# Two-layer hybrid of sparse attention, state-space scan and gated feed-forward

A Trainium2 kernel in Tile, and a series of changes to it. Each change is traced through the code, then its result is given.

The kernel runs two layers over 256 tokens of width 1024, with the residual `xT` kept feature-major in SBUF. Every fp32 weight chunk is loaded on the sync queue into one of five `raw` slots, then split by the scalar and vector engines into a high and a low float32r part, and each product with a weight block is three matmuls accumulated in PSUM. PSUM is used as eight one-bank tiles: four `acc`, two `sa` and two `sb`. `take()` hands out the weight chunks in order and also steps generators for norms, attention and scan, whose instructions are placed between the large matmuls. Dependencies are recorded from the tile accesses and turned into semaphore waits, and tiles of one tag share slots that are released after their last access.

## The inputs

The reference program's inputs, by name, type and shape:

~~~text
x: float32 [1, 256, 1024]
norm_mix_w: float32 [2, 1024]
w_in: float32 [2, 1024, 9320]
ssd_conv_w: float32 [2, 4, 3072]
ssd_conv_b: float32 [2, 3072]
ssd_dt_bias: float32 [2, 32]
ssd_a_log: float32 [2, 32]
ssd_d: float32 [2, 32]
ssd_norm_w: float32 [2, 2048]
w_proj_attn: float32 [2, 1024, 1024]
w_proj_ssd: float32 [2, 2048, 1024]
w_out: float32 [2, 1024, 1024]
norm_ffn_w: float32 [2, 1024]
ffn_w_up: float32 [2, 1024, 5632]
ffn_conv_w: float32 [2, 3, 5632]
ffn_conv_b: float32 [2, 5632]
ffn_w_down: float32 [2, 2816, 1024]
norm_final_w: float32 [1024]
~~~

## The kernel

This version passes the check below.

~~~python
from contextlib import ExitStack
import numpy as np
import concourse.bass as bass
import concourse.tile as tile
from concourse import mybir
from concourse._compat import with_exitstack
F32 = mybir.dt.float32
F32R = mybir.dt.float32r
I32 = mybir.dt.int32
AF = mybir.ActivationFunctionType
OP = mybir.AluOpType
AX = mybir.AxisListType
PSUM = bass.MemoryType.PSUM
DRAM = bass.MemoryType.DRAM
P = 128
L = 2
T = 256
D = 1024
KD = D // P
NH = 8
NF = 22
XT = 24
EPS = 1e-6
SCALE = 128 ** -0.5
FILL = -3.0e38
TAKEN = -3.4e38
BIG = 1.0e30
TOPK = 64
RAW_BUFS = 5
SPLIT_BUFS = 3
FIRST_PAIRS = 4
_SMALL = {}
_n = 0
for _name, _w in (("nmw", L * KD), ("nfw", L * KD), ("nlw", KD), ("cw", L * 4 * XT), ("cb", L * XT),
                  ("dsk", L * 16), ("snw", L * 16), ("fw", L * 3 * 2 * NF), ("fb", L * 2 * NF),
                  ("dtb", L * 32), ("alog", L * 32)):
    _SMALL[_name] = (_n, _w)
    _n += _w
SMALL_W = _n
EARLY_FFN = {2: (17, "z0", "z1"), 3: (14, "z2", "z3"), 0: (6, "s0", "s1"), 1: (1, "s2", "s3"),
             4: (12, "x0", "x1"), 5: (10, "x2", "x3"), 6: (3, "ths", "ths"), 7: (24, "Xt", "pT")}
EARLY_MIX = {2: (21, "big0", "big0"), 3: (16, "big1", "big1"), 4: (16, "hxh", "hxh"), 5: (14, "hxl", "hxl"),
             6: (13, "ths", "ths"), 7: (10, "Xt", "pT")}
EARLY_CONV = {6: (6, "x0", "x1")}
GATES = (2, 5, 7, 11, 14, 17, 20, 21)
ROPE_W = 16 * 2 + 16 * 2 + 8 * 2 + 8 * 2
@with_exitstack
def hybrid_kernel(ctx: ExitStack, tc: tile.TileContext, a: dict, out: bass.AP):
    nc = tc.nc
    const = ctx.enter_context(tc.tile_pool(name="const", bufs=1))
    wraw = ctx.enter_context(tc.tile_pool(name="wraw", bufs=RAW_BUFS))
    wsp = ctx.enter_context(tc.tile_pool(name="wsp", bufs=SPLIT_BUFS))
    act = ctx.enter_context(tc.tile_pool(name="act", bufs=1))
    tmp = ctx.enter_context(tc.tile_pool(name="tmp", bufs=2))
    psum = ctx.enter_context(tc.tile_pool(name="psum", bufs=2, space=PSUM))
    dram = ctx.enter_context(tc.tile_pool(name="dram", bufs=1, space=DRAM))
    def pst(tag, shape, bufs):
        t = psum.tile([P, 512], F32, name=tag, tag=tag, bufs=bufs)
        n = int(np.prod(shape[1:]))
        v = t[:shape[0], :n]
        if len(shape) == 3:
            v = v.rearrange("p (a b) -> p a b", a=shape[1])
        return v
    chunks, order, early = [], [], {}
    def add(src, b=8, c=128):
        order.append(len(chunks))
        chunks.append((src, b, c))
    def make_early(base, tiles):
        for e, (back, t0, t1) in tiles.items():
            early[base + e] = (t0, t1)
            if base > e:
                order.remove(base + e)
                order.insert(order.index(base - back) + 1, base + e)
    bases = []
    for l in range(L):
        bases.append(len(chunks))
        for c in range(2):
            for j in range(4):
                add(a["wi"][l, c, j], 2, 308)
        for c in range(3):
            for j in range(4):
                add(a["wq"][l, c, j], 2, 512)
        for i in range(24):
            add(a["wx"][l, i])
            if i in GATES:
                add(a["wgs"][l, GATES.index(i)])
        for n in range(8):
            if n == FIRST_PAIRS:
                for i in range(16):
                    add(a["wz"][l, i])
            add(a["wga"][l, n])
            add(a["wpa"][l, n])
        for j in range(8):
            add(a["wp1"][l, j])
        for n in range(4):
            add(a["wp2"][l, n, :, 0:8])
            add(a["wp2"][l, n, :, 8:16])
        for j in range(4):
            add(a["wo1"][l, j])
        for j in range(4):
            add(a["wo2"][l, j])
        for j in range(4):
            add(a["wu1"][l, j])
        for j in range(40):
            add(a["wu2"][l, j])
        for j in range(11):
            add(a["wd1"][l, j])
        for n in range(4):
            add(a["wd2"][l, n, :, 0:8])
            add(a["wd2"][l, n, :, 8:16])
            add(a["wd2"][l, n, :, 16:22], 6)
        make_early(len(chunks) - 12 - 11 - 44, EARLY_FFN)
    for base in bases:
        make_early(base, EARLY_MIX)
        make_early(base + 20, EARLY_CONV)
    st = {"cur": 0, "prep": 0, "dma": 0, "now": 0, "mm": None}
    lanes = {"norm": [], "attn": [], "scan": []}
    def side(lane, gen, delay):
        lanes[lane].append([st["now"] + delay, gen])
    def side_step(lane):
        q = lanes[lane]
        with tc.issue_after(st["mm"].ins):
            d = next(q[0][1], None)
        if d is None:
            q.pop(0)
        else:
            q[0][0] = st["now"] + d
    def side_steps():
        st["now"] += 1
        for lane, q in lanes.items():
            if q and q[0][0] <= st["now"]:
                side_step(lane)
    def finish(lane, left=0):
        while len(lanes[lane]) > left:
            side_step(lane)
    raws, splits = {}, {}
    def load_some():
        while st["dma"] < len(order) and st["dma"] < st["prep"] + RAW_BUFS:
            i = order[st["dma"]]
            src, b, c = chunks[i]
            r = wraw.tile([P, 8 * 128], F32, name="raw", tag="raw")
            nc.sync.dma_start(r[:, :b * c].rearrange("p (b c) -> p b c", b=b), src)
            raws[i] = r[:, :b * c]
            st["dma"] += 1
    def split_tiles(j):
        if j in early:
            t0, t1 = early[j]
            if t0 == t1:
                t = act.tile([P, 2, 8 * 128], F32R, name=f"e{t0}", tag=t0)
                return [t[:, 0], t[:, 1]]
            return [(tmp if t in ("Xt", "pT") else act).tile([P, 8 * 128], F32R, name=f"e{t}", tag=t, bufs=1)
                    for t in (t0, t1)]
        return [wsp.tile([P, 8 * 128], F32R, name=t, tag=t) for t in ("whi", "wlo")]
    def take():
        i = st["cur"]
        with tc.high_priority():
            load_some()
            while st["prep"] < len(order):
                j = order[st["prep"]]
                if j not in early and sum(k not in early for k in splits) == SPLIT_BUFS:
                    break
                src, b, c = chunks[j]
                hi, lo = (t[:, :b * c] for t in split_tiles(j))
                r = raws.pop(j)
                nc.scalar.copy(out=hi, in_=r)
                nc.vector.tensor_sub(lo, r, hi.bitcast(F32))
                splits[j] = [t.rearrange("p (b c) -> p b c", b=b) for t in (hi, lo)]
                st["prep"] += 1
                load_some()
        st["cur"] += 1
        if st["mm"] is not None:
            side_steps()
        return splits.pop(i)
    one = tmp.tile([P, P], F32, name="one", tag="sq", bufs=2)
    nc.vector.memset(one, 1.0)
    ones_r = const.tile([P, P], F32R, name="ones")
    nc.vector.tensor_copy(ones_r, one)
    ones = ones_r.bitcast(F32)
    warm = const.tile([P, 1], F32, name="warm")
    nc.scalar.activation(warm, ones[:, 0:1], AF.Exp)
    small = const.tile([P, SMALL_W], F32, name="small")
    nc.gpsimd.dma_start(small[:, :L * KD], a["small"][:, :L * KD])
    xT = act.tile([P, KD, T], F32, name="xT")
    with tc.high_priority():
        nc.sync.dma_start(xT[:, 0:1, :], a["x"][:, 0:1, :])
    nc.scalar.dma_start(xT[:, 1:2, :], a["x"][:, 1:2, :])
    nc.scalar.dma_start(xT[:, 2:5, :], a["x"][:, 2:5, :])
    nc.scalar.dma_start(xT[:, 5:8, :], a["x"][:, 5:8, :])
    nc.gpsimd.dma_start(small[:, L * KD:], a["small"][:, L * KD:])
    ident = const.tile([P, P], F32, name="ident")
    nc.gpsimd.dma_start(ident, a["ident"])
    tri = const.tile([P, P], F32, name="tri")
    nc.gpsimd.dma_start(tri, a["tri"])
    rope = const.tile([P, 2, ROPE_W], F32, name="rope")
    nc.gpsimd.dma_start(rope, a["rope"])
    cmask = const.tile([P, P], F32, name="cmask")
    nc.gpsimd.dma_start(cmask, a["cmask"])
    neg = const.tile([P, P], F32, name="neg")
    nc.vector.tensor_scalar(neg, cmask, -FILL, FILL, op0=OP.mult, op1=OP.add)
    def sm(name, l=None, n=None):
        o, w = _SMALL[name]
        v = small[:, o:o + w]
        if l is not None:
            v = v[:, l * (w // L):(l + 1) * (w // L)]
        return v
    half = const.tile([P, L * 5 * XT], F32, name="half")
    o0 = _SMALL["cw"][0]
    nc.vector.tensor_scalar(half, small[:, o0:o0 + L * 5 * XT], 0.5, None, op0=OP.mult)
    def cw(l, j, i):
        o = l * 4 * XT + j * XT + i
        return half[:, o:o + 1]
    def cb(l, i):
        o = L * 4 * XT + l * XT + i
        return half[:, o:o + 1]
    def fw(l, j, i):
        o = _SMALL["fw"][0] + l * 3 * 2 * NF + j * 2 * NF + i
        return small[:, o:o + 1]
    def fb(l, i):
        o = _SMALL["fb"][0] + l * 2 * NF + i
        return small[:, o:o + 1]
    def col(name, l, i):
        return sm(name, l)[:, i:i + 1]
    def rsqrt_col(src, n, scale, eps):
        m = tmp.tile([P, 8], F32, name="nm", tag="nm", bufs=2)[:, :n]
        y = tmp.tile([P, 8], F32, name="ny", tag="ny", bufs=3)[:, :n]
        t = tmp.tile([P, 8], F32, name="nt", tag="nt", bufs=2)[:, :n]
        nc.vector.tensor_scalar(m, src, scale, eps, op0=OP.mult, op1=OP.add)
        nc.vector.tensor_scalar(y.bitcast(I32), m.bitcast(I32), -0.5, float(0x5f3759df), op0=OP.mult, op1=OP.add)
        nc.vector.tensor_mul(t, y, y)
        nc.vector.tensor_mul(t, t, m)
        nc.vector.scalar_tensor_tensor(t, t, -10.0 / 3, t, op0=OP.add, op1=OP.mult)
        nc.vector.scalar_tensor_tensor(y, t, 5.0, y, op0=OP.add, op1=OP.mult)
        nc.vector.tensor_mul(t, y, y)
        nc.vector.scalar_tensor_tensor(t, t, -0.5 * 0.375 ** 3, m, op0=OP.mult, op1=OP.mult)
        nc.vector.scalar_tensor_tensor(y, t, 1.5 * 0.375, y, op0=OP.add, op1=OP.mult)
        return y
    def diagonal(cols):
        dg = tmp.tile([P, 2, 2, P], F32R, name="dg", tag="dg", bufs=1)
        for c in range(2):
            nc.scalar.activation(dg[:, 0, c, :], ident, AF.Copy, scale=cols[:, c:c + 1])
            nc.vector.scalar_tensor_tensor(dg[:, 1, c, :], ident, cols[:, c:c + 1], dg[:, 0, c, :].bitcast(F32),
                                           op0=OP.mult, op1=OP.subtract)
        return dg
    def row_of(dg, ptag, pbufs, tag):
        ps = pst(ptag, [P, T], pbufs)
        for i in range(2):
            nc.tensor.matmul(ps, ones_r, dg[:, i].rearrange("p a b -> p (a b)"), start=i == 0, stop=i == 1)
        r = tmp.tile([P, T], F32, name=tag, tag=tag, bufs=1)
        nc.scalar.copy(out=r, in_=ps)
        return r
    class Normed:
        def __init__(self, nw, split=True):
            self.nw = nw
            self.acc = tmp.tile([P, T], F32, name="ssq", tag="ssq", bufs=3)
            if split:
                self.h = [act.tile([P, 4, T], F32R, name=f"uh{i}", tag=t) for i, t in enumerate(("Bm", "Cm"))]
                self.l = [act.tile([P, 4, T], F32R, name=f"ul{i}", tag=t) for i, t in enumerate(("lg0", "lg1"))]
            else:
                self.xw = act.tile([P, KD, T], F32, name="xw", tag="hxh")
            self.split = split
        def hi(self, k):
            return self.h[k // 4][:, k % 4, :]
        def lo(self, k):
            return self.l[k // 4][:, k % 4, :]
        def ready(self, k):
            x = xT[:, k, :]
            if self.split:
                w = self.nw[:, k:k + 1]
                nc.scalar.activation(self.hi(k), x, AF.Copy, scale=w)
                nc.vector.scalar_tensor_tensor(self.lo(k), x, w, self.hi(k).bitcast(F32),
                                               op0=OP.mult, op1=OP.subtract)
            if k == 0:
                nc.scalar.activation(self.acc, x, AF.Square)
            else:
                sq = tmp.tile([P, T], F32, name="sq", tag="sq", bufs=2)
                nc.scalar.activation(sq, x, AF.Square)
                if k == KD - 1:
                    self.sq = sq
                else:
                    nc.gpsimd.tensor_add(self.acc, self.acc, sq)
            if not self.split:
                nc.scalar.activation(self.xw[:, k, :], x, AF.Copy, scale=self.nw[:, k:k + 1])
        def scaled(self):
            h = act.tile([P, KD, T], F32R, name="hxh", tag="hxh")
            l = act.tile([P, KD, T], F32R, name="hxl", tag="hxl")
            for k in range(KD):
                t = tmp.tile([P, T], F32, name="ht", tag="ct", bufs=3)
                nc.vector.scalar_tensor_tensor(t, xT[:, k, :], self.nw[:, k:k + 1], self.row, op0=OP.mult, op1=OP.mult)
                nc.scalar.copy(out=h[:, k, :], in_=t)
                nc.vector.tensor_sub(l[:, k, :], t, h[:, k, :].bitcast(F32))
            return (lambda k: h[:, k, :]), (lambda k: l[:, k, :])
        def factor(self):
            ps = pst("sb", [P, 2], 2)
            for c in range(2):
                for i, t in enumerate((self.acc, self.sq)):
                    nc.tensor.matmul(ps[:, c:c + 1], t[:, c * P:(c + 1) * P], ones[:, 0:1], start=i == 0, stop=i == 1)
            with tc.high_priority():
                self.cols = rsqrt_col(ps, 2, 1.0 / D, EPS)
                if not self.split:
                    return
                dg = diagonal(self.cols)
            yield 1
            self.row = row_of(dg, "sb", 2, "rrow")
    def acc_tile():
        return pst("acc", [P, T], 4)
    def feed(ps, w, hi, lo, ks, first, last):
        for j, k in enumerate(ks):
            f, e = first and j == 0, last and j == len(ks) - 1
            nc.tensor.matmul(ps, w[0][:, j, :], hi(k), start=f, stop=False)
            nc.tensor.matmul(ps, w[0][:, j, :], lo(k), start=False, stop=False)
            st["mm"] = nc.tensor.matmul(ps, w[1][:, j, :], hi(k), start=False, stop=e)
    def k_outer(n_pairs, hi, lo):
        pss = [acc_tile() for _ in range(4)]
        for j in range(n_pairs):
            wh, wl = take()
            wh = wh.rearrange("p (k n) c -> p k n c", k=2)
            wl = wl.rearrange("p (k n) c -> p k n c", k=2)
            for kk in range(2):
                for n in range(4):
                    feed(pss[n], (wh[:, kk, n:n + 1, :], wl[:, kk, n:n + 1, :]), hi, lo, [2 * j + kk],
                         j == 0 and kk == 0, j == n_pairs - 1 and kk == 1)
        return pss
    def n_outer(parts):
        ps = acc_tile()
        for i, (hi, lo, ks) in enumerate(parts):
            feed(ps, take(), hi, lo, ks, i == 0, i == len(parts) - 1)
        return ps
    nrm = Normed(sm("nmw", 0))
    for k in range(KD):
        nrm.ready(k)
    side("norm", nrm.factor(), 2)
    for l in range(L):
        tok = [act.tile([P, 8 * T], F32, name=f"big{t}", tag=f"big{t}")[:, :1856] for t in range(2)]
        V = [act.tile([P, T], F32, name=f"V{t}", tag=f"V{t}") for t in range(2)]
        wd = act.tile([P, 2, 40], F32, name="wd", tag="wd")
        def rotate(v, t, heads, dim, rot, o):
            h = rot // 2
            x = v.rearrange("p (h d) -> p h d", h=heads)
            cc = rope[:, t, o:o + rot][:, None, :].to_broadcast([P, heads, rot])
            sn = rope[:, t, o + rot:o + rot + h][:, None, :].to_broadcast([P, heads, h])
            sp = rope[:, t, o + rot + h:o + 2 * rot][:, None, :].to_broadcast([P, heads, h])
            r = tmp.tile([P, 160 * 2], F32, name="rot", tag="rot", bufs=2)[:, :heads * rot]
            r = r.rearrange("p (h d) -> p h d", h=heads)
            nc.vector.tensor_mul(r[:, :, 0:h], x[:, :, h:rot], sn)
            nc.vector.tensor_mul(r[:, :, h:rot], x[:, :, 0:h], sp)
            nc.vector.tensor_mul(x[:, :, 0:rot], x[:, :, 0:rot], cc)
            nc.vector.tensor_add(x[:, :, 0:rot], x[:, :, 0:rot], r)
        qiT = act.tile([P, 4, T], F32, name="qiT", tag="s0")
        kk4 = act.tile([P, 4, T], F32, name="kk4", tag="s1")
        kiT, kT = kk4[:, 0, :], kk4[:, 1:3, :]
        qT = [act.tile([P, 4, T], F32, name=f"qT{g}", tag=f"s{2 + g}") for g in range(2)]
        bias = [act.tile([P, (b + 1) * P], F32, name=f"bias{b}", tag=f"bias{b}") for b in range(2)]
        def index_stage():
            for t in range(2):
                s = slice(t * P, (t + 1) * P)
                rotate(tok[t][:, 0:576], t, 9, 64, 16, 64)
                kd = tmp.tile([P, 2, 64], F32, name="kd", tag="kd", bufs=1)
                nc.vector.tensor_copy(kd, tok[t][:, 512:576][:, None, :].to_broadcast([P, 2, 64]))
                yield 1
                ps = pst("sa", [P, 4, P], 2)
                for i in range(4):
                    nc.tensor.transpose(ps[:, i, :], tok[t][:, i * P:(i + 1) * P], ident)
                nc.scalar.copy(out=qiT[:, :, s], in_=ps)
                ps = pst("sa", [P, P], 2)
                nc.tensor.transpose(ps, kd.rearrange("p a b -> p (a b)"), ident)
                nc.scalar.copy(out=kiT[:, s], in_=ps)
            for b in range(2):
                yield 1
                yield from choose(b)
        def choose(b):
            qs = slice(b * P, (b + 1) * P)
            nk = (b + 1) * P
            dg = slice(b * P, nk)
            sc = tmp.tile([P, T], F32, name="sc", tag="sc", bufs=1)[:, :nk]
            for h in range(0, 8, 4):
                if h:
                    yield 1
                pss = [pst("sa", [P, 2, nk], 2) for _ in range(2)]
                for i in range(2):
                    for e in range(2):
                        hs = slice(e * 64, (e + 1) * 64)
                        nc.tensor.matmul(pss[e][:, i, :], qiT[hs, h // 2 + i, qs], kiT[hs, :nk], start=True, stop=True)
                for e in range(2):
                    rl = tmp.tile([P, 2 * T], F32, name="rl", tag="w2", bufs=2)[:, :2 * nk]
                    rl = rl.rearrange("p (a b) -> p a b", a=2)
                    nc.scalar.activation(rl, pss[e], AF.Relu)
                    for i in range(2):
                        hd = h + 2 * i + e
                        w = wd[:, b, hd:hd + 1]
                        if hd:
                            nc.vector.scalar_tensor_tensor(sc, rl[:, i, :], w, sc, op0=OP.mult, op1=OP.add)
                            continue
                        nc.vector.scalar_tensor_tensor(sc[:, dg], rl[:, i, dg], w, neg, op0=OP.mult, op1=OP.add)
                        if b:
                            nc.vector.tensor_scalar(sc[:, :P], rl[:, i, :P], w, None, op0=OP.mult)
            for i in range(TOPK // 8):
                m8 = tmp.tile([P, 8], F32, name="m8", tag="m8", bufs=2)
                nc.vector.max(out=m8, in_=sc)
                nc.vector.match_replace(out=sc, in_to_replace=m8, in_values=sc, imm_value=TAKEN)
            nc.vector.tensor_scalar(bias[b], sc, TAKEN, None, op0=OP.is_equal)
            nc.vector.tensor_mul(bias[b][:, dg], bias[b][:, dg], cmask)
            nc.vector.tensor_scalar(bias[b], bias[b], BIG, -BIG, op0=OP.mult, op1=OP.add)
        def heads_stage(o, n, dst):
            for t in range(2):
                rotate(tok[t][:, o:o + n * P], t, n, P, 32, 0)
            yield 1
            for t in range(2):
                ps = pst("sa", [P, n, P], 2)
                for i in range(n):
                    nc.tensor.transpose(ps[:, i, :], tok[t][:, o + i * P:o + (i + 1) * P], ident)
                nc.scalar.copy(out=dst[:, :, t * P:(t + 1) * P], in_=ps)
        dt = act.tile([P, 2, 32], F32, name="dt", tag="dt")
        dA = act.tile([P, 2, 32], F32, name="dA", tag="dA")
        Pc = act.tile([P, 2, 32], F32, name="Pc", tag="Pc")
        nP = act.tile([P, 2, 32], F32, name="nP", tag="nP")
        dec = act.tile([P, 32], F32, name="dec", tag="dec")
        prd = dram.tile([32, 2, P], F32, name=f"prd{l}")
        def decay_stage():
            def f64(tag):
                return tmp.tile([P, 2, 32], F32, name=tag, tag=tag, bufs=1)
            xd, u, z, z2, pl = f64("xd"), f64("u"), f64("z"), f64("z2"), f64("pl")
            ea = tmp.tile([P, 32], F32, name="ea", tag="ea", bufs=1)
            nc.scalar.activation(ea, sm("alog", l), AF.Exp)
            nc.vector.tensor_add(xd, wd[:, :, 8:40], sm("dtb", l)[:, None, :].to_broadcast([P, 2, 32]))
            nc.vector.scalar_tensor_tensor(u, xd, -1.0, xd, op0=OP.mult, op1=OP.min)
            nc.scalar.activation(u, u, AF.Exp)
            nc.vector.tensor_scalar(z, u, 2.0, None, op0=OP.add)
            nc.vector.reciprocal(z, z)
            nc.vector.tensor_mul(z, z, u)
            nc.vector.tensor_mul(z2, z, z)
            nc.vector.tensor_scalar(pl, z2, 2.0 / 17, None, op0=OP.mult)
            for n in range(15, 1, -2):
                nc.vector.scalar_tensor_tensor(pl, pl, 2.0 / n, z2, op0=OP.add, op1=OP.mult)
            nc.vector.scalar_tensor_tensor(pl, pl, 2.0, z, op0=OP.add, op1=OP.mult)
            nc.vector.scalar_tensor_tensor(dt, xd, 0.0, pl, op0=OP.max, op1=OP.add)
            nc.vector.tensor_mul(dA, dt, ea[:, None, :].to_broadcast([P, 2, 32]))
            yield 2
            ps = pst("sb", [P, 3, 32], 2)
            for c in range(2):
                nc.tensor.matmul(ps[:, c, :], tri, dA[:, c, :], start=True, stop=True)
            nc.tensor.matmul(ps[:, 2, :], ones, dA[:, 0, :], start=True, stop=True)
            nc.vector.tensor_copy(Pc, ps[:, 0:2, :])
            nc.vector.tensor_scalar(nP, Pc, -1.0, None, op0=OP.mult)
            nc.vector.tensor_sub(dec, Pc[:, 0, :], ps[:, 2, :])
            nc.scalar.activation(dec, dec, AF.Exp)
            ps = pst("sb", [32, 2, P], 2)
            for c in range(2):
                nc.tensor.matmul(ps[:, c, :], dA[:, c, :], tri, start=True, stop=True)
            pr = tmp.tile([32, 2, P], F32, name="pr", tag="rot", bufs=2)
            nc.scalar.copy(out=pr, in_=ps)
            nc.gpsimd.dma_start(prd, pr)
        for c in range(5):
            n = 308 if c < 2 else 512
            pss = [pst("acc", [P, n], 4) for _ in range(2)]
            for j in range(4):
                wh, wl = take()
                for kk in range(2):
                    k = 2 * j + kk
                    f, e = k == 0, k == KD - 1
                    for t in range(2):
                        s = slice(t * P, (t + 1) * P)
                        nc.tensor.matmul(pss[t], nrm.hi(k)[:, s], wh[:, kk, :], start=f, stop=False)
                        nc.tensor.matmul(pss[t], nrm.hi(k)[:, s], wl[:, kk, :], start=False, stop=False)
                        st["mm"] = nc.tensor.matmul(pss[t], nrm.lo(k)[:, s], wh[:, kk, :], start=False, stop=e)
            for t in range(2):
                r = nrm.cols[:, t:t + 1]
                if c == 0:
                    nc.scalar.activation(tok[t][:, 0:308], pss[t], AF.Copy, scale=r)
                elif c == 1:
                    nc.scalar.activation(tok[t][:, 308:576], pss[t][:, 0:268], AF.Copy, scale=r)
                    nc.scalar.activation(wd[:, t, :], pss[t][:, 268:308], AF.Copy, scale=r)
                elif c == 2:
                    nc.scalar.activation(tok[t][:, 1600:1856], pss[t][:, 0:256], AF.Copy, scale=r)
                    nc.scalar.activation(V[t], pss[t][:, 256:512], AF.Copy, scale=r)
                else:
                    o = 576 + (c - 3) * 512
                    nc.scalar.activation(tok[t][:, o:o + 512], pss[t], AF.Copy, scale=r)
            if c == 1:
                side("attn", index_stage(), 1)
                side("scan", decay_stage(), 1)
            elif c == 2:
                side("attn", heads_stage(1600, 2, kT), 1)
            elif c > 2:
                side("attn", heads_stage(576 + (c - 3) * 512, 4, qT[c - 3]), 1)
        finish("norm")
        hi, lo = nrm.scaled()
        aH = [act.tile([P, 4, T], F32R, name=f"aH{g}", tag=f"z{g}") for g in range(2)]
        aL = [act.tile([P, 4, T], F32R, name=f"aL{g}", tag=f"z{2 + g}") for g in range(2)]
        lgs, pTs = {}, {}
        def weights(b, g):
            qs, nk = slice(b * P, (b + 1) * P), (b + 1) * P
            lg = act.tile([P, 4 * T], F32, name="lg", tag=f"lg{g}")[:, :4 * nk]
            lg = lgs[b, g] = lg.rearrange("p (a b) -> p a b", a=4)
            mx = tmp.tile([P, 4], F32, name="mx", tag="mx", bufs=2)
            for h in range(0, 4, 2):
                ps = pst("sa", [P, 2, nk], 2)
                for e in range(2):
                    nc.tensor.matmul(ps[:, e, :], qT[g][:, h + e, qs], kT[:, g, :nk], start=True, stop=True)
                for e in range(2):
                    nc.vector.tensor_tensor_reduce(lg[:, h + e, :], ps[:, e, :], bias[b], scale=SCALE, scalar=FILL,
                                                   op0=OP.add, op1=OP.max, accum_out=mx[:, h + e:h + e + 1])
            nc.vector.tensor_scalar(mx, mx, -1.0, None, op0=OP.mult)
            su = tmp.tile([P, 4], F32, name="su", tag="su", bufs=2)
            for h in range(4):
                nc.scalar.activation(lg[:, h, :], lg[:, h, :], AF.Exp, bias=mx[:, h:h + 1],
                                     accum_out=su[:, h:h + 1])
            nc.vector.reciprocal(su, su)
            for h in range(4):
                nc.scalar.activation(lg[:, h, :], lg[:, h, :], AF.Copy, scale=su[:, h:h + 1])
        def weights_t(b, g):
            pT = pTs[b, g] = tmp.tile([P, 2, 4, P], F32, name="pT", tag="pT", bufs=1)
            for kt in range(b + 1):
                ps = pst("sa", [P, 4, P], 2)
                for h in range(4):
                    nc.tensor.transpose(ps[:, h, :], lgs[b, g][:, h, kt * P:(kt + 1) * P], ident)
                nc.scalar.copy(out=pT[:, kt], in_=ps)
        def values(b, g):
            qs = slice(b * P, (b + 1) * P)
            ps = pst("sa", [P, 4, P], 2)
            for kt in range(b + 1):
                nc.tensor.matmul(ps, V[kt][:, g * P:(g + 1) * P], pTs[b, g][:, kt], start=kt == 0, stop=kt == b)
            nc.scalar.copy(out=aH[g][:, :, qs], in_=ps)
            nc.vector.tensor_sub(aL[g][:, :, qs], ps, aH[g][:, :, qs].bitcast(F32))
        def attention():
            weights(0, 0)
            yield 2
            weights(0, 1)
            yield 2
            weights_t(0, 0)
            yield 2
            values(0, 0)
            weights(1, 0)
            yield 2
            weights_t(0, 1)
            yield 2
            values(0, 1)
            weights(1, 1)
            yield 4
            weights_t(1, 0)
            yield 2
            values(1, 0)
            yield 2
            weights_t(1, 1)
            yield 2
            values(1, 1)
        side("attn", attention(), 10)
        def conv_tile(i, dst):
            ps = n_outer([(hi, lo, range(KD))])
            v = tmp.tile([P, T], F32, name="cv", tag="cv", bufs=3)
            nc.scalar.activation(v, ps, AF.Identity, scale=cw(l, 3, i), bias=cb(l, i))
            for j in range(1, 4):
                nc.vector.scalar_tensor_tensor(v[:, j:], ps[:, :T - j], cw(l, 3 - j, i), v[:, j:],
                                               op0=OP.mult, op1=OP.add)
            th = tmp.tile([P, T], F32, name="ct", tag="ct", bufs=3)
            nc.scalar.activation(th, v, AF.Tanh)
            nc.vector.scalar_tensor_tensor(dst, th, 1.0, v, op0=OP.add, op1=OP.mult)
        def gate(t):
            ps = n_outer([(hi, lo, range(KD))])
            nc.scalar.activation(t, ps, AF.Tanh, scale=0.5)
            return t
        ths = act.tile([P, KD, T], F32, name="ths", tag="ths")
        Bm = act.tile([P, 4, T], F32, name="Bm", tag="Bm")
        Cm = act.tile([P, 4, T], F32, name="Cm", tag="Cm")
        xs = [None] * 4
        def gated(i):
            if i in GATES:
                gate(ths[:, GATES.index(i), :])
        for g in range(4):
            conv_tile(16 + g, Bm[:, g, :])
            gated(2 * g)
            conv_tile(20 + g, Cm[:, g, :])
            gated(2 * g + 1)
        def scan(g):
            heads = slice(8 * g, 8 * g + 8)
            bc = act.tile([P, 8, 2, P], F32, name="bc", tag=f"big{g % 2}")
            nc.gpsimd.dma_start(bc.rearrange("p a b c -> p (a b c)"),
                                prd[heads].rearrange("a b c -> (a b c)")[None, :].to_broadcast([P, 8 * T]))
            yield 1
            cbm = tmp.tile([P, 2, P], F32, name="cbm", tag="cbm", bufs=2)
            Xt = tmp.tile([P, 2, 8, 64], F32, name="Xt", tag="Xt", bufs=1)
            def turn(c):
                ps = pst("sb", [P, 4, P], 2)
                for i in range(4):
                    nc.tensor.transpose(ps[:, i, :], xs[g][:, i, c * P:(c + 1) * P], ident)
                nc.vector.tensor_mul(Xt[:, c], ps.rearrange("p a (b c) -> p (a b) c", b=2),
                                     dt[:, c, heads][:, :, None].to_broadcast([P, 8, 64]))
            def decays(c):
                E = bc[:, :, c, :]
                for h in range(8):
                    nc.scalar.activation(E[:, h, :], E[:, h, :], AF.Relu, bias=nP[:, c, 8 * g + h:8 * g + h + 1])
                nc.scalar.activation(E, E, AF.Exp, scale=-1.0)
            def masked(c):
                E = bc[:, :, c, :]
                nc.vector.tensor_mul(E, E, cbm[:, c, :][:, None, :].to_broadcast([P, 8, P]))
            def within(c):
                ps = pst("sb", [P, 4, P], 2)
                for h in range(8):
                    nc.tensor.matmul(ps[64 * (h % 2):64 * (h % 2) + 64, h // 2, :], Xt[:, c, h, :], bc[:, h, c, :],
                                     start=True, stop=True)
                for i in range(4):
                    y = xs[g][:, i, c * P:(c + 1) * P]
                    nc.vector.scalar_tensor_tensor(y, y, col("dsk", l, 4 * g + i), ps[:, i, :], op0=OP.mult, op1=OP.add)
            ps = pst("sb", [P, 2, P], 2)
            for c in range(2):
                s = slice(c * P, (c + 1) * P)
                nc.tensor.matmul(ps[:, c, :], Bm[:, g, s], Cm[:, g, s], start=True, stop=True)
            nc.vector.tensor_mul(cbm, ps, tri[:, None, :].to_broadcast([P, 2, P]))
            turn(0)
            Xd = tmp.tile([P, 8, 64], F32, name="Xd", tag="w2", bufs=2)
            nc.vector.tensor_mul(Xd, Xt[:, 0], dec[:, heads][:, :, None].to_broadcast([P, 8, 64]))
            decays(0)
            yield 1
            turn(1)
            ps = pst("sb", [P, P], 2)
            nc.tensor.transpose(ps, Bm[:, g, 0:P], ident)
            bt = tmp.tile([P, P], F32, name="bt", tag="bt", bufs=1)
            nc.scalar.copy(out=bt, in_=ps)
            masked(0)
            eo = tmp.tile([P, 4, P], F32, name="eo", tag="w2", bufs=2)
            bv = bc.rearrange("p (a e) b c -> p a e b c", e=2)
            for e in range(2):
                hs = slice(64 * e, 64 * e + 64)
                nc.scalar.activation(eo[hs], bv[hs, :, e, 1, :], AF.Exp, scale=-1.0)
            decays(1)
            yield 1
            ps = pst("sb", [P, 512], 2)
            nc.tensor.matmul(ps, bt, Xd.rearrange("p a b -> p (a b)"), start=True, stop=True)
            stt = tmp.tile([P, 4, P], F32, name="stt", tag="w2", bufs=2)
            nc.scalar.copy(out=stt, in_=ps.rearrange("p (a b) -> p a b", a=4))
            within(0)
            masked(1)
            yield 1
            ps = pst("sb", [P, 4, P], 2)
            for i in range(4):
                nc.tensor.matmul(ps[:, i, :], stt[:, i, :], Cm[:, g, P:T], start=True, stop=True)
            nc.vector.tensor_mul(eo, ps, eo)
            yield 1
            within(1)
            nc.vector.tensor_add(xs[g][:, :, P:T], xs[g][:, :, P:T], eo)
        for g in range(4):
            xs[g] = act.tile([P, 4, T], F32, name=f"xs{g}", tag=f"x{g}")
            for i in range(4):
                conv_tile(4 * g + i, xs[g][:, i, :])
                gated(8 + 4 * g + i)
            side("scan", scan(g), 1)
        mgs = [act.tile([P, 4, T], F32, name=f"mg{g}", tag=f"lg{g}") for g in range(2)]
        mg = [mgs[n // 4][:, n % 4, :] for n in range(8)]
        def gate_and_project(n):
            finish("attn")
            th = gate(tmp.tile([P, T], F32, name="gv", tag="cv", bufs=3))
            ps = n_outer([(lambda k: aH[k // 4][:, k % 4, :], lambda k: aL[k // 4][:, k % 4, :], range(8))])
            nc.vector.scalar_tensor_tensor(mg[n], th, 1.0, ps, op0=OP.add, op1=OP.mult)
        for n in range(FIRST_PAIRS):
            gate_and_project(n)
        bH, bL = [None] * 4, [None] * 4
        def gated_norm(g, y, acc):
            ps = pst("sb", [P, 2], 2)
            for c in range(2):
                nc.tensor.matmul(ps[:, c:c + 1], acc[:, c * P:(c + 1) * P], ones[:, 0:1], start=True, stop=True)
            with tc.high_priority():
                dg = diagonal(rsqrt_col(ps, 2, 1.0 / 512, 4 * EPS))
            yield 1
            row = row_of(dg, "sb", 2, "grow")
            bH[g] = act.tile([P, 4, T], F32R, name=f"bH{g}", tag=f"s{g}")
            if g % 2 == 0:
                bL[g] = act.tile([P, 8, T], F32R, name=f"bL{g}", tag=f"big{g // 2}")
                bL[g + 1] = bL[g][:, 4:8]
            for i in range(4):
                nc.vector.scalar_tensor_tensor(y[:, i, :], y[:, i, :], col("snw", l, 4 * g + i), row,
                                               op0=OP.mult, op1=OP.mult)
                nc.scalar.copy(out=bH[g][:, i, :], in_=y[:, i, :])
                nc.vector.tensor_sub(bL[g][:, i, :], y[:, i, :], bH[g][:, i, :].bitcast(F32))
        for g in range(4):
            finish("scan", 3 - g)
            y = xs[g]
            for i in range(4):
                ps = n_outer([(hi, lo, range(KD))])
                th = tmp.tile([P, T], F32, name="zt", tag="ct", bufs=3)
                nc.scalar.activation(th, ps, AF.Tanh, scale=0.5)
                nc.vector.scalar_tensor_tensor(th, th, 1.0, ps, op0=OP.add, op1=OP.mult)
                nc.vector.tensor_mul(y[:, i, :], y[:, i, :], th)
                sq = tmp.tile([P, T], F32, name="sq", tag="sq", bufs=2)
                if i == 0:
                    acc = tmp.tile([P, T], F32, name="ssq", tag="ssq", bufs=3)
                    nc.scalar.activation(acc, y[:, i, :], AF.Square)
                else:
                    nc.scalar.activation(sq, y[:, i, :], AF.Square)
                    nc.gpsimd.tensor_add(acc, acc, sq)
            side("norm", gated_norm(g, y, acc), 3)
        for n in range(FIRST_PAIRS, 8):
            gate_and_project(n)
        mH = act.tile([P, KD, T], F32R, name="mH", tag="hxh")
        mL = act.tile([P, KD, T], F32R, name="mL", tag="hxl")
        bh = lambda k: bH[k // 4][:, k % 4, :]
        bl = lambda k: bL[k // 4][:, k % 4, :]
        def merge(n, ps):
            t = ths[:, n, :]
            nc.vector.scalar_tensor_tensor(t, t, 1.0, ps, op0=OP.add, op1=OP.mult)
            nc.vector.tensor_add(mg[n], mg[n], t)
            nc.scalar.copy(out=mH[:, n, :], in_=mg[n])
            nc.vector.tensor_sub(mL[:, n, :], mg[n], mH[:, n, :].bitcast(F32))
        for n, ps in enumerate(k_outer(8, bh, bl)):
            merge(n, ps)
        for n in range(4, 8):
            merge(n, n_outer([(bh, bl, range(0, 8)), (bh, bl, range(8, 16))]))
        mh = lambda k: mH[:, k, :]
        ml = lambda k: mL[:, k, :]
        nrm = Normed(sm("nfw", l))
        def residual(n, ps, scale):
            nc.vector.scalar_tensor_tensor(xT[:, n, :], ps, scale, xT[:, n, :], op0=OP.mult, op1=OP.add)
            nrm.ready(n)
        for n, ps in enumerate(k_outer(4, mh, ml)):
            residual(n, ps, 0.5)
        for n in range(4, 8):
            residual(n, n_outer([(mh, ml, range(8))]), 0.5)
        side("norm", nrm.factor(), 2)
        tags = [f"{t}{g}" for t in "szx" for g in range(4)]
        fH = [act.tile([P, 4, T], F32R, name=f"fH{g}", tag=tags[2 * g]) for g in range(6)]
        fL = [act.tile([P, 4, T], F32R, name=f"fL{g}", tag=tags[2 * g + 1]) for g in range(6)]
        def ffn_conv(uu, i):
            v = tmp.tile([P, T], F32, name="cv", tag="cv", bufs=3)
            nc.scalar.activation(v, uu, AF.Identity, scale=fw(l, 2, i), bias=fb(l, i))
            for j in range(1, 3):
                nc.vector.scalar_tensor_tensor(v[:, j:], uu[:, :T - j], fw(l, 2 - j, i), v[:, j:],
                                               op0=OP.mult, op1=OP.add)
            return v
        def pair(i, pg, pv):
            g = ffn_conv(pg, i)
            sg = tmp.tile([P, T], F32, name="ct", tag="ct", bufs=3)
            nc.scalar.activation(sg, g, AF.Silu)
            v = ffn_conv(pv, NF + i)
            nc.vector.tensor_mul(v, v, sg)
            h = fH[i // 4][:, i % 4, :]
            nc.scalar.copy(out=h, in_=v)
            nc.vector.tensor_sub(fL[i // 4][:, i % 4, :], v, h.bitcast(F32))
        def times_factor(ps):
            t = tmp.tile([P, T], F32, name="cu", tag="cu", bufs=4)
            nc.vector.tensor_mul(t, ps, nrm.row)
            return t
        pss = k_outer(4, nrm.hi, nrm.lo)
        finish("norm")
        us = [times_factor(ps) for ps in pss]
        hi, lo = nrm.scaled()
        pair(0, us[0], us[1])
        pair(1, us[2], us[3])
        for i in range(2, 4):
            pg = times_factor(n_outer([(nrm.hi, nrm.lo, range(8))]))
            pair(i, pg, times_factor(n_outer([(nrm.hi, nrm.lo, range(8))])))
        for i in range(4, NF):
            pg = n_outer([(hi, lo, range(8))])
            pv = n_outer([(hi, lo, range(8))])
            pair(i, pg, pv)
        fh = lambda k: fH[k // 4][:, k % 4, :]
        fl = lambda k: fL[k // 4][:, k % 4, :]
        last = l == L - 1
        nrm = Normed(sm("nlw") if last else sm("nmw", l + 1), not last)
        for n, ps in enumerate(k_outer(11, fh, fl)):
            residual(n, ps, 1.0)
        for n in range(4, 8):
            ps = n_outer([(fh, fl, range(0, 8)), (fh, fl, range(8, 16)), (fh, fl, range(16, 22))])
            residual(n, ps, 1.0)
        side("norm", nrm.factor(), 3)
    finish("norm")
    y = act.tile([P, 2, 2, 512], F32, name="y", tag="hxl")
    for c in range(2):
        for h in range(2):
            ps = pst("acc", [P, 512], 4)
            for i in range(4):
                nc.tensor.transpose(ps[:, i * P:(i + 1) * P], nrm.xw[:, 4 * h + i, c * P:(c + 1) * P], ident)
            o = y[:, c, h, :]
            r = nrm.cols[:, c:c + 1]
            if h:
                nc.vector.tensor_scalar(o, ps, r, None, op0=OP.mult)
            else:
                nc.scalar.activation(o, ps, AF.Copy, scale=r)
        nc.sync.dma_start(out[c * P:(c + 1) * P, :], y[:, c].rearrange("p a b -> p (a b)"))
def _n_outer(w):
    l, k, n = w.shape
    return np.ascontiguousarray(w.reshape(l, k // P, P, n // P, P).transpose(0, 3, 2, 1, 4))
def _k_outer(w):
    l, k, n = w.shape
    return np.ascontiguousarray(w.reshape(l, k // 256, 2, P, n // P, P).transpose(0, 1, 3, 2, 4, 5)
                                ).reshape(l, k // 256, P, 2 * n // P, P)
def _wide(w, n):
    l, k, m = w.shape
    return np.ascontiguousarray(w.reshape(l, k // 256, 2, P, m // n, n).transpose(0, 4, 1, 3, 2, 5))
def _feat(v):
    v = np.asarray(v)
    v = v.reshape(*v.shape[:-1], v.shape[-1] // P, P)
    return np.moveaxis(v, -1, 0).reshape(P, -1)
def _rope():
    def table(rot):
        inv = np.float32(500000.0) ** (-np.arange(0, rot, 2, dtype=np.float32) / np.float32(rot))
        ang = np.arange(T, dtype=np.float32)[:, None] * inv.astype(np.float32)[None, :]
        c, s = np.cos(ang), np.sin(ang)
        return np.concatenate([c, c, -s, s], axis=1)
    t = np.concatenate([table(32), table(16)], axis=1).astype(np.float32)
    return np.ascontiguousarray(t.reshape(2, P, ROPE_W).transpose(1, 0, 2))
def kernel(**inputs):
    import concourse.bacc as bacc
    from concourse.bass_utils import run_bass_kernel_spmd
    i = {k: np.asarray(v) for k, v in inputs.items()}
    w = i["w_in"]
    up = i["ffn_w_up"].reshape(L, D, 2, NF, P).transpose(0, 1, 3, 2, 4).reshape(L, D, 2 * NF * P)
    arrays = {
        "x": np.ascontiguousarray(i["x"][0].reshape(T, KD, P).transpose(2, 1, 0)),
        "wi": _wide(np.concatenate([w[:, :, 1536:2120], w[:, :, 7240:7272]], axis=2), 308),
        "wq": _wide(w[:, :, 0:1536], 512)[:, [2, 0, 1]],
        "wx": _n_outer(w[:, :, 4168:7240])[:, [16, 20, 17, 21, 18, 22, 19, 23] + list(range(16))],
        "wz": _n_outer(w[:, :, 2120:4168]),
        "wga": _n_outer(w[:, :, 7272:8296]),
        "wgs": _n_outer(w[:, :, 8296:9320]),
        "wpa": _n_outer(i["w_proj_attn"]),
        "wp1": _k_outer(i["w_proj_ssd"][:, :, :512]),
        "wp2": _n_outer(i["w_proj_ssd"][:, :, 512:]),
        "wo1": _k_outer(i["w_out"][:, :, :512]),
        "wo2": _n_outer(i["w_out"][:, :, 512:]),
        "wu1": _k_outer(up[:, :, :512]),
        "wu2": _n_outer(up[:, :, 512:]),
        "wd1": _k_outer(i["ffn_w_down"][:, :, :512]),
        "wd2": _n_outer(i["ffn_w_down"][:, :, 512:]),
        "small": np.concatenate([
            _feat(i["norm_mix_w"]), _feat(i["norm_ffn_w"]), _feat(i["norm_final_w"]),
            _feat(i["ssd_conv_w"]), _feat(i["ssd_conv_b"]), _feat(np.repeat(i["ssd_d"], 64, axis=1)),
            _feat(i["ssd_norm_w"]), _feat(i["ffn_conv_w"]), _feat(i["ffn_conv_b"]),
            np.broadcast_to(i["ssd_dt_bias"].reshape(1, -1), (P, L * 32)),
            np.broadcast_to(i["ssd_a_log"].reshape(1, -1), (P, L * 32))], axis=1),
        "ident": np.eye(P, dtype=np.float32),
        "tri": np.triu(np.ones((P, P), np.float32)),
        "cmask": np.tril(np.ones((P, P), np.float32)),
        "rope": _rope(),
    }
    nc = bacc.Bacc("TRN2", target_bir_lowering=False, num_devices=1)
    feeds, args = {}, {}
    for name, v in arrays.items():
        v = np.ascontiguousarray(v)
        feeds[f"in_{name}_dram"] = v
        args[name] = nc.dram_tensor(f"in_{name}_dram", v.shape, mybir.dt.from_np(v.dtype), kind="ExternalInput").ap()
    out = nc.dram_tensor("out_0_dram", (T, D), F32, kind="ExternalOutput").ap()
    with tile.TileContext(nc, schedule_with_timeline_sim=True) as tc:
        hybrid_kernel(tc, args, out)
    r = run_bass_kernel_spmd(nc, [feeds], core_ids=[0])
    y = np.asarray(r.results[0]["out_0_dram"])
    return y.reshape(1, T, D)
~~~

## The check

Each version is built for the chip and then run in the instruction-level simulator with its race detector on. The run must end, and the outputs must be finite and agree with the reference within bounds. A version can fail by a data race (a PSUM bank conflict among them), a semaphore race, a deadlock, NaN or inf, wrong values, a read of memory that it has not written, or a refusal by the build. The simulator fills memory that was never written with NaN and refuses most reads of bytes that still belong to an earlier tile. Tile gives a tile its slot at its first write; tiles of one tag take their slots in the order in which the code first writes them, while other ready work may be reordered; a deadlock over slots is found when the kernel is built.

## Change 1, to the kernel above

~~~diff
--- before.py
+++ after.py
@@ -303,27 +303,29 @@
             self.row = row_of(dg, "sb", 2, "rrow")
     def acc_tile():
         return pst("acc", [P, T], 4)
-    def feed(ps, w, hi, lo, ks, first, last):
+    def feed_high(ps, wh, hi, lo, ks, first):
         for j, k in enumerate(ks):
-            f, e = first and j == 0, last and j == len(ks) - 1
-            nc.tensor.matmul(ps, w[0][:, j, :], hi(k), start=f, stop=False)
-            nc.tensor.matmul(ps, w[0][:, j, :], lo(k), start=False, stop=False)
-            st["mm"] = nc.tensor.matmul(ps, w[1][:, j, :], hi(k), start=False, stop=e)
+            nc.tensor.matmul(ps, wh[:, j, :], hi(k), start=first and j == 0, stop=False)
+            nc.tensor.matmul(ps, wh[:, j, :], lo(k), start=False, stop=False)
+    def feed_low(ps, wl, hi, ks, last):
+        for j, k in enumerate(ks):
+            st["mm"] = nc.tensor.matmul(ps, wl[:, j, :], hi(k), start=False, stop=last and j == len(ks) - 1)
     def k_outer(n_pairs, hi, lo):
         pss = [acc_tile() for _ in range(4)]
         for j in range(n_pairs):
-            wh, wl = take()
-            wh = wh.rearrange("p (k n) c -> p k n c", k=2)
-            wl = wl.rearrange("p (k n) c -> p k n c", k=2)
+            wh, wl = (w.rearrange("p (k n) c -> p k n c", k=2) for w in take())
             for kk in range(2):
                 for n in range(4):
-                    feed(pss[n], (wh[:, kk, n:n + 1, :], wl[:, kk, n:n + 1, :]), hi, lo, [2 * j + kk],
-                         j == 0 and kk == 0, j == n_pairs - 1 and kk == 1)
+                    feed_high(pss[n], wh[:, kk, n:n + 1, :], hi, lo, [2 * j + kk], j == 0 and kk == 0)
+            for n in range(4):
+                feed_low(pss[n], wl[:, :, n, :], hi, [2 * j, 2 * j + 1], j == n_pairs - 1)
         return pss
     def n_outer(parts):
         ps = acc_tile()
         for i, (hi, lo, ks) in enumerate(parts):
-            feed(ps, take(), hi, lo, ks, i == 0, i == len(parts) - 1)
+            wh, wl = take()
+            feed_high(ps, wh, hi, lo, ks, i == 0)
+            feed_low(ps, wl, hi, ks, i == len(parts) - 1)
         return ps
     nrm = Normed(sm("nmw", 0))
     for k in range(KD):
~~~

The change splits `feed` into `feed_high` and `feed_low`, so that all products with the high weights of a chunk are issued before those with its low weights. Two things are to be checked: whether each accumulator in `pss` gets one `start` on its first matmul and one `stop` on its last, and whether `wl[:, :, n, :]` pairs each weight block with the matching `hi(k)`.

`pst("acc", [P, T], 4)` backs each accumulator with a [P, 512] fp32 tile, 2 KiB per partition, one bank. The Trainium skill's page "PSUM — Partial Sum Buffer" states that the starting matmul clears the written bits of its own bank only, so four open groups do not disturb each other. In `k_outer`, `first` is `j == 0 and kk == 0` with a one-entry `ks`, so each `pss[n]` gets one `start`, on its first matmul. Each pair then adds four high and two low matmuls; `stop` needs `j == n_pairs - 1` and the second entry of `ks`, the final matmul of that bank. In `n_outer`, an eight-block part is 16 high and 8 low matmuls, with `start` only in part 0 and `stop` only at the end of the last part. Each group is opened and closed once.

`_k_outer` stores row block `2 * j + kk`, column block n, at index `kk * 4 + n`, and `k=2` in the rearrange splits that index into (kk, n). `wl[:, :, n, :]` is therefore two blocks, kk = 0 and 1, met by `hi(2 * j)` and `hi(2 * j + 1)`. The same 24 products per eight blocks are summed, in another order.

Verdict: it passes the check.

Result: the version passed the check.

## Change 2, to the kernel above

~~~diff
--- before.py
+++ after.py
@@ -27,6 +27,7 @@
 BIG = 1.0e30
 TOPK = 64
 RAW_BUFS = 5
+WARM = 9
 SPLIT_BUFS = 3
 FIRST_PAIRS = 4
 _SMALL = {}
@@ -183,10 +184,16 @@
     xT = act.tile([P, KD, T], F32, name="xT")
     with tc.high_priority():
         nc.sync.dma_start(xT[:, 0:1, :], a["x"][:, 0:1, :])
-    nc.scalar.dma_start(xT[:, 1:2, :], a["x"][:, 1:2, :])
-    nc.scalar.dma_start(xT[:, 2:5, :], a["x"][:, 2:5, :])
-    nc.scalar.dma_start(xT[:, 5:8, :], a["x"][:, 5:8, :])
+        nc.scalar.dma_start(small[:, :L * KD], a["small"][:, :L * KD])
+        nc.scalar.dma_start(xT[:, 1:2, :], a["x"][:, 1:2, :])
+        for k in range(2, KD, 2):
+            loads = nc.scalar.dma_start(xT[:, k:k + 2, :], a["x"][:, k:k + 2, :])
+    idle = pst("sb", [P, 4, P], 2)
+    for i in range(WARM):
+        nc.tensor.matmul(idle, ones_r, ones_r[:, None, :].to_broadcast([P, 4, P]), start=True, stop=True)
     nc.gpsimd.dma_start(small[:, L * KD:], a["small"][:, L * KD:])
+    power = const.tile([P, 8], F32, name="power")
+    nc.vector.memset(power, -0.5)
     ident = const.tile([P, P], F32, name="ident")
     nc.gpsimd.dma_start(ident, a["ident"])
     tri = const.tile([P, P], F32, name="tri")
@@ -462,11 +469,13 @@
                         nc.tensor.matmul(pss[t], nrm.hi(k)[:, s], wh[:, kk, :], start=f, stop=False)
                         nc.tensor.matmul(pss[t], nrm.hi(k)[:, s], wl[:, kk, :], start=False, stop=False)
                         st["mm"] = nc.tensor.matmul(pss[t], nrm.lo(k)[:, s], wh[:, kk, :], start=False, stop=e)
+            if c == 0:
+                first = pss
+                continue
             for t in range(2):
                 r = nrm.cols[:, t:t + 1]
-                if c == 0:
-                    nc.scalar.activation(tok[t][:, 0:308], pss[t], AF.Copy, scale=r)
-                elif c == 1:
+                if c == 1:
+                    nc.scalar.activation(tok[t][:, 0:308], first[t], AF.Copy, scale=r)
                     nc.scalar.activation(tok[t][:, 308:576], pss[t][:, 0:268], AF.Copy, scale=r)
                     nc.scalar.activation(wd[:, t, :], pss[t][:, 268:308], AF.Copy, scale=r)
                 elif c == 2:
~~~

The change adds a scalar-queue load of the first columns of `small`, regroups the `xT` loads, adds warm-up matmuls and a `power` tile, and defers the readout of `first`. Two things are to be checked: whether the two loads of `small[:, :L * KD]` are ordered with each other and with its readers, and whether the four `acc` slots suffice while `first` is held.

`nc.gpsimd.dma_start(small[:, :L * KD], ...)` and the new `nc.scalar.dma_start(small[:, :L * KD], ...)` write the same 16 columns from the same source. Both are traced on the tile `small`, so the write-after-write dependency makes the scalar one wait for the full completion of the gpsimd one; `tc.high_priority()` changes rank, not dependencies. The gpsimd load waits for nothing on the scalar queue. `Normed.ready` reads columns 0 to 7 later in the program and waits for the second write. Writes and readers are ordered. The `xT` loads cover blocks 0, 1, 2-3, 4-5 and 6-7, each once.

At `c == 0` two `acc` tiles are filled and kept as `first`; at `c == 1` two more fill the remaining two of four slots. The `c == 1` readouts then read all four, and only after them does `c == 2` ask for slots. Those readouts need `nrm.cols`, which `factor` with delay 2 produces at the third `take()` of `c == 0`, through the `sb` tag. `idle` is written only by its nine matmuls and frees its `sb` slot after them. No readout waits for a later matmul, so four slots suffice.

Verdict: it passes the check.

Result: the version passed the check.

## Change 3, to the kernel above

~~~diff
--- before.py
+++ after.py
@@ -179,7 +179,6 @@
     warm = const.tile([P, 1], F32, name="warm")
     nc.scalar.activation(warm, ones[:, 0:1], AF.Exp)
     small = const.tile([P, SMALL_W], F32, name="small")
-    nc.gpsimd.dma_start(small[:, :L * KD], a["small"][:, :L * KD])
     xT = act.tile([P, KD, T], F32, name="xT")
     with tc.high_priority():
         nc.sync.dma_start(xT[:, 0:1, :], a["x"][:, 0:1, :])
~~~

The change deletes the gpsimd DMA into `small[:, :L * KD]` and leaves every other line as it was. Two things are to be checked: whether every column of `small` that `sm("nmw", ...)` returns is written before `Normed.ready` reads it, and whether the DMA into `small[:, L * KD:]` covers every other field at the offsets in `_SMALL`.

`_SMALL` begins with `("nmw", L * KD)`, so this field has offset 0 and width 16. The deleted line was the one DMA that covered `small[:, :L * KD]`; the remaining load starts at column `L * KD`, which is 16. `Normed(sm("nmw", 0))` takes columns 0 to 7 as `nw`. `ready(0)` sets `w = self.nw[:, k:k + 1]` and passes it as `scale` to `nc.scalar.activation(self.hi(k), x, AF.Copy, scale=w)`. No instruction precedes that read with a write to these columns, so no dependency makes it wait for one, and the activation reads bytes of `small` that nothing ever wrote. The vector operation for `self.lo(k)` repeats the read, but it needs `self.hi(k)` and comes later.

The other fields begin at offset 16 with `nfw` and end at `SMALL_W`, 824. `nc.gpsimd.dma_start(small[:, L * KD:], ...)` writes exactly columns 16 to 823, and `half` reads from offset 40, so this part holds.

The fault is met in the first normalisation of layer 0. On a chip the scale would be whatever SBUF held, so the result would not be defined there either.

Verdict: it reads memory that it has not written, or goes out of bounds.

Result: the version read memory that it had not written, or went out of bounds.

~~~text
RuntimeError: Attempt to read data for sbuf tensor small_81 (id: 9) accessed memory that's uninitialized
~~~
